# A change to a kernel

A Trainium2 kernel in raw Bass. Each change is traced through the code before it is run; then its result is given, and at the end why.

## The inputs

From the reference program:

~~~python
D_MODEL = 1024
BATCH = 1
SEQ = 256
DEPTH = 2
N_MIXERS = 2
N_META = 16
GDN_HEADS = 8
GDN_HEAD_DIM = 128
GDN_WIDTH = GDN_HEADS * GDN_HEAD_DIM
GDN_CONV = 4
CHUNK = 64
META_PAD = (-N_META) % CHUNK
SC_WIDTH = D_MODEL
SC_CONV = 3
D_FF = 2816
FFN_CONV = 3
N_LAYERS_A = (DEPTH + 1) // 2
N_LAYERS_B = DEPTH // 2
ALPHA = (2.0 * DEPTH) ** 0.25
BETA_INIT = (8.0 * DEPTH) ** -0.25
LN_EPS = 1e-5
RMS_EPS = 1e-6
L2_EPS = 1e-6
Q_BLOCK = 128
P_DIM = 256
MLA_HEADS = 8
MLA_NOPE = 64
MLA_ROPE = 32
MLA_V = 64
Q_LORA = 256
KV_LORA = 256
ROPE_BASE = 10000.0
SB_HEADS = 8
SB_DIM = 64
FOX_HEADS = 16
FOX_DIM = 64
D_FF_2 = ((-(-8 * D_MODEL // 3)) + 255) // 256 * 256
DEEPNORM_ALPHA = (2.0 * DEPTH) ** 0.25
DEEPNORM_BETA = (8.0 * DEPTH) ** -0.25
N_EVEN = (DEPTH + 1) // 2
N_ODD = DEPTH // 2
IN_A = Q_LORA + KV_LORA + MLA_ROPE
IN_B = 3 * SB_HEADS * SB_DIM
IN_C = 3 * FOX_HEADS * FOX_DIM + FOX_HEADS
MIX_A = MLA_HEADS * MLA_V + SB_HEADS * SB_DIM
def setup_inputs(seed=0):
    out = dict(first_inputs(seed))
    for name, value in second_inputs(seed + 1).items():
        if name != "x":
            out[name + "_2"] = value
    return out
def setup_inputs(seed=0):
    import zlib
    import numpy as np
    out = dict(_drawn_inputs(seed))
    spreads = {}
    factors = {'a_norm': 8.0, 'a_q_norm_2': 8.0, 'a_kv_norm_2': 8.0, 'ple_b_gate_2': 8.0}
    for name, (base, spread) in spreads.items():
        noise = np.random.default_rng([zlib.crc32(name.encode()), seed]).standard_normal(out[name].shape)
        drawn = base * np.exp(spread * noise) if base else spread * noise
        out[name] = __import__('jax').numpy.asarray(drawn.astype(out[name].dtype))
    for name, factor in factors.items():
        out[name] = (out[name] * factor).astype(out[name].dtype)
    return out
~~~

## The kernel

This version passes the check below. Parts that the changes do not touch are left out, as marked.

~~~python
from contextlib import ExitStack
import numpy as np
import concourse.bass as bass
from concourse import mybir
F32 = mybir.dt.float32
F32R = mybir.dt.float32r
ALU = mybir.AluOpType
ACT = mybir.ActivationFunctionType
AX = mybir.AxisListType.X
P = 128
D = 1024
KT = D // P
SEQ, META = 256, 16
L = SEQ + META
# ... lines 15 to 18 left out
PAD = CH - META
LP = L + PAD
NCH = LP // CH
NPAIR = 3
ALPHA = 4.0 ** 0.25
RING = 4
# ... lines 25 to 30 left out
U = {}
NU = 0
for _n, _c in _SIZES:
    U[_n] = NU
# ... lines 35 to 56 left out
def build(nc, w, h0, par, ca, cb, pin, out):
    with ExitStack() as ctx:
        sems = {}
        def S(name):
            if name not in sems:
                sems[name] = ctx.enter_context(nc.semaphore(name))
            return sems[name]
        def sb(name, shape, dt=F32, where=ctx):
            return where.enter_context(nc.sbuf_tensor(name, shape, dt))
        raw = sb("raw", [P, RING, D])
# ... lines 67 to 71 left out
        x_hi = sb("x_hi", [P, KT, L], F32R)
        x_lo = sb("x_lo", [P, KT, L], F32R)
        prm = sb("prm", [P, NPC])
        con = sb("con", [P, NCA])
        std = sb("std", [P, 2, LP])
        rstd = sb("rstd", [P, 2, LP])
        eps = sb("eps", [P, 2])
        warm = sb("warm", [P, 8])
        bank = [ctx.enter_context(nc.psum_tensor(f"bank{i}", [P, 512], F32)) for i in range(8)]
        acc, misc = bank[:4], bank[4:]
        def C(name, rows=slice(0, P), n=None):
            n = dict(_CONST_A)[name] if n is None else n
            return con[rows, CA[name]:CA[name] + n]
        def par_col(name, j):
            return prm[:, bass.ds(PC[name] + j, 1)] if not isinstance(j, int) else prm[:, PC[name] + j:PC[name] + j + 1]
        def col_sum(j, n):
            return con[:, CA["one_col"] + 15 - j:CA["one_col"] + 15 - j + n]
# ... lines 89 to 91 left out
        def kq_slot(i):
            return sq[:, :, :].rearrange("p a n -> p (a n)")[:, i * LP:i * LP + LP]
        kbg = flat(r, 4, 8, D).rearrange("p (a n) -> p a n", a=HEADS_A)
        eg_buf = flat(sq, 4, 8, D).rearrange("p (b n) -> p b n", b=2)
        with ExitStack() as gdn:
            kqv = sb("kqv", [P, 24, LP], where=gdn)
# ... lines 98 to 106 left out
            tok = sb("tok", [P, 14, NPAIR, 8], where=gdn)
# ... lines 108 to 115 left out
        p_hi = sb("p_hi", [P, 2, 2, SEQ], F32R)
        p_lo = sb("p_lo", [P, 2, 2, SEQ], F32R)
# ... lines 118 to 125 left out
        with ExitStack() as ple:
            pp = sb("pp", [P, KT, SEQ], where=ple)
        with ExitStack() as att:
            c_hi = sb("c_hi", [P, 4, SEQ], F32R, where=att)
            c_lo = sb("c_lo", [P, 4, SEQ], F32R, where=att)
            q_m = sb("q_m", [P, 8, SEQ], where=att)
            k_m = sb("k_m", [P, 8, SEQ], where=att)
            v_m = sb("v_m", [P, 2, 512], where=att)
# ... lines 134 to 147 left out
        def halves(t):
            return [slice(0, 64)] if t == 0 else [slice(0, 64), slice(64, 128)]
# ... lines 150 to 155 stand in the diff
            return t.rearrange("p a (b two n) -> p a b two n", two=2, n=1 << lv)[:, :, :, side, :]
        def chunk_of(c):
            t = (c + 1) // 2
            half = 0 if c == 0 else (c - 1) % 2
# ... lines 160 to 167 stand in the diff
                for b in range(RING):
                    sp.wait_ge(S("lo_ready"), i * RING + (b + 1))
                    sp.dma_start(raw[:, b, :], w[bass.ds(i * RING + (RING + b), 1)].rearrange("a p n -> (a p) n")
                                 ).then_inc(S(f"raw{b}"), 16)
            for u in range(RING + n * RING, NU):
                sp.wait_ge(S("lo_ready"), u - RING + 1)
                sp.dma_start(raw[:, u % RING, :], w[u]).then_inc(S(f"raw{u % RING}"), 16)
            for m in range(KT):
                sp.wait_ge(S("ple_h"), KT + m + 1)
                sp.dma_start(out[:, m, :], h[:, m, 0:SEQ]).then_inc(S("stored"), 16)
            sp.wait_ge(S("stored"), 16 * KT)
        def units(eng, u0, n, body):
            pre = RING if u0 < RING < n else 0
            full = (n - pre) // RING
            full = full if full > 1 else 0
            for b in range(pre):
                body(u0 + b, u0 + b, b)
            if full:
                with eng.Fori(0, full) as i:
                    for b in range(RING):
                        body(i * RING + (u0 + pre + b), u0 + pre + b, i * RING + (pre + b))
            for b in range(pre + full * RING, n):
                body(u0 + b, u0 + b, b)
# ... lines 191 to 193 left out
        def _(pe):
            x_sets = [0]
            def start_unit(u, s, wait_acc=True):
                pe.wait_ge(S("lo_ready"), u + 1)
                if wait_acc and s >= RING:
                    pe.wait_ge(S("acc_used"), u - (RING - 1))
# ... lines 200 to 203 left out
            def panels(u0, n, N, new_x=False):
                def body(u, s, j, x_before=None):
                    slot = s % RING
                    start_unit(u, s)
                    for k in range(KT):
                        if x_before is not None:
                            pe.wait_ge(S("x_ready"), x_before + k + 1)
                        c = slice(k * P, k * P + P)
                        mm = three(acc[slot][:, 0:N], w_hi[:, slot, c], w_lo[:, slot, c], x_hi[:, k, 0:N],
                                   x_lo[:, k, 0:N], k == 0, k == KT - 1)
                    mm.then_inc(S("unit_done"), 1)
                if new_x:
                    body(u0, u0, 0, KT * x_sets[0])
                    x_sets[0] += 1
                units(pe, u0 + new_x, n - new_x, body)
            def down(u0, N):
                pe.wait_ge(S("acc_used"), u0)
                pe.wait_ge(S("a_ready"), FT * (downs[0] + 1) + 2)
                def one(u, s, k, first, last):
                    slot = s % RING
                    pe.wait_ge(S("lo_ready"), u + 1)
                    xh, xl = at(a_hi, k, slice(0, N)), at(a_lo, k, slice(0, N))
                    for m in range(KT):
                        c = slice(m * P, m * P + P)
                        mm = three(bank[m][:, 0:N], w_hi[:, slot, c], w_lo[:, slot, c], xh, xl, first, last)
                    mm.then_inc(S("unit_done"), 1)
                for k in range(2):
                    one(u0 + k, u0 + k, k, k == 0, False)
                with pe.Fori(0, (FT - 6) // RING) as i:
                    for b in range(RING):
                        one(i * RING + (u0 + 2 + b), u0 + 2 + b, i * RING + (2 + b), False, False)
                for k in range(FT - 4, FT):
# ... lines 236 to 247 stand in the diff
                        mm = pe.matmul(misc[1][:, 0:N], C("ones"), sq[:, m, 0:N], start=(m == 0), stop=(m == KT - 1))
                mm.then_inc(S("ln_var"), 1)
# ... lines 250 to 274 stand in the diff
                    pe.wait_ge(S("g_diff"), t)
                pe.matmul(misc[0][:, :], C("half_ones"), flat(r, 0, 2, 512), start=True, stop=True).then_inc(S("g_row"), 1)
# ... lines 277 to 279 left out
                pe.matmul(misc[1][:, :], C("half_ones"), flat(r, 2, 4, 512), start=True, stop=True).then_inc(S("beta_row"), 1)
                if t:
                    pe.wait_ge(S("qk_ready"), t)
                for hd in range(HEADS_A):
                    for n, rows in enumerate(halves(t)):
                        cols = slice(PAIR_AT[t] + 64 * n, PAIR_AT[t] + 64 * n + 64)
                        pe.matmul(acc[0][rows, hd * CH:hd * CH + CH], kqv[:, hd, cols], kqv[:, hd, cols], start=True, stop=True)
                        mm = pe.matmul(acc[1][rows, hd * CH:hd * CH + CH], kqv[:, hd, cols], kqv[:, 8 + hd, cols], start=True, stop=True)
# ... lines 288 to 297 left out
            for lv in range(6):
                for t in range(NPAIR):
                    st = lv * NPAIR + t
                    if lv == 0:
                        pe.wait_ge(S("e_ready"), t + 1)
                        if t == 0:
                            pe.wait_ge(S("qk_ready"), NPAIR)
                    else:
                        pe.wait_ge(S("xy_ready"), st - NPAIR + 1)
# ... lines 307 to 355 left out
            for c in range(NCH):
                t, rows, cols = chunk_of(c)
                if c == 0:
                    pe.wait_ge(S("w_ready"), NCH)
                    pe.wait_ge(S("u_ready"), NPAIR)
# ... lines 361 to 378 left out
            for hd in range(HEADS_A):
                pe.wait_ge(S("o_sq"), hd + 1)
                mm = pe.matmul(misc[2][0:8, 0:N_MIX], col_sum(hd, 8), sq[:, hd, 0:N_MIX], start=(hd == 0), stop=(hd == HEADS_A - 1))
            mm.then_inc(S("o_sum"), 1)
            for hd in range(HEADS_A):
# ... lines 384 to 386 left out
                pe.matmul(misc[2 + hd % 2][:, 0:N_MIX], C("ones", slice(0, 8)), kqv[0:8, 16 + hd, 0:N_MIX], start=True, stop=True).then_inc(S("o_spread"), 1)
            panels(U["a_out"], 8, N_MIX, True)
            layer_norm(0, U["a_out"], N_MIX, False)
            panels(U["up0"], 2 * FT, N_MIX, True)
            down(U["down0"], N_FFN0)
            layer_norm(1, U["down0"], N_FFN0, True)
            panels(U["b_in"], 24, N_FFN0, True)
            panels(U["b_out"], 8, N_B, True)
            layer_norm(2, U["b_out"], N_B, False)
# ... lines 396 to 403 stand in the diff
                    slot = s % RING
                    pe.wait_ge(S("lo_ready"), s + 1)
                    for i in range(2):
                        for kk in range(2):
# ... lines 408 to 422 stand in the diff
                        c = slice(k * 512 + m * P, k * 512 + m * P + P)
# ... lines 424 to 441 stand in the diff
                pe.matmul(o[:, 0:128], kq[1][:, 0:P], kq[0][:, 0:P], start=True, stop=True)
                return pe.matmul(o[:, 128:384], kq[1][:, P:SEQ], kq[0][:, 0:SEQ], start=True, stop=True)
# ... lines 444 to 514 left out
            for pair in range(4):
# ... lines 516 to 520 left out
                for hd in heads:
                    pe.wait_ge(S("sb_att"), hd + 1)
                    rows = slice(64 * (hd % 2), 64 * (hd % 2) + 64)
                    ob = acc[pair]
                    if hd % 2 == 0:
                        pe.wait_ge(S("o_split"), pair + 1)
                    weights = probT[:, hd % 2, :]
                    pe.matmul(ob[rows, 0:256], v_s[:, 0, hd * 64:hd * 64 + 64], weights[:, 0:256], start=True, stop=False)
                    pe.matmul(ob[rows, 128:256], v_s[:, 1, hd * 64:hd * 64 + 64], weights[:, 256:384], start=False, stop=True).then_inc(S("pv_done"), 1)
            panels(U["m_out"], 8, SEQ, True)
            layer_norm(4, U["m_out"], SEQ, False)
# ... lines 532 to 549 stand in the diff
            mm.then_inc(S("dcum_turned"), 1)
            pe.wait_ge(S("dcum_copied"), 1)
            pe.wait_ge(S("acc_used"), U["f_out"])
            o_base[0] = 8
            softmax_heads(16, 8, scores_fox, lambda i, hd: v_f[:, i, hd // 8, (hd % 8) * 64:(hd % 8) * 64 + 64])
            panels(U["f_out"], 8, SEQ, True)
            layer_norm(6, U["f_out"], SEQ, False)
            ffn_and_ple(1, 7, U["up3"], U["down3"], U["proj1"], U["gate1"])
        @block.scalar
        def _(act):
            A = nc.scalar.activation
            def split(u, s):
                if isinstance(s, int) and s >= NU:
                    return
                slot = s % RING
                act.wait_ge(S(f"raw{slot}"), (u - slot) * 4 + 16 if not isinstance(u, int) else 16 * (u // RING + 1))
                if s >= RING:
                    act.wait_ge(S("unit_done"), u - (RING - 1))
                A(w_hi[:, slot, :], raw[:, slot, :], ACT.Copy).then_inc(S("hi_ready"), 1)
            def ahead(u, s):
                split(u + RING, s + RING)
            x_sets = [0]
            def layer_norm(n, N):
                A(warm[:, n:n + 1], eps[:, 0:1], ACT.Sqrt)
                for j in range(4):
                    act.wait_ge(S("ln_centred"), 4 * n + j + 1)
                    A(sq[:, 2 * j:2 * j + 2, 0:N], r[:, 2 * j:2 * j + 2, 0:N], ACT.Square).then_inc(S("ln_sq"), 1)
                act.wait_ge(S("ln_var"), n + 1)
                A(std[:, 0, 0:N], misc[1][:, 0:N], ACT.Sqrt, bias=eps[:, 0:1], scale=1.0 / D).then_inc(S("ln_std"), 1)
                for k in range(KT):
                    act.wait_ge(S("ln_scaled"), KT * n + k + 1)
                    A(x_hi[:, k, 0:N], r[:, k, 0:N], ACT.Identity, bias=par_col(f"ln_b{n}", k)).then_inc(S("x_hi"), 1)
                x_hi_n[0] += KT
            x_hi_n = [0]
# ... lines 584 to 594 stand in the diff
            act.wait_ge(S("unit_done"), 1)
            A(ba[:, PAD:LP], acc[U["ba"] % RING][:, 0:L], ACT.Copy).then_inc(S("ba_copied"), 1)
            ahead(U["ba"], U["ba"])
            def kqv_unit(u, s, j):
                c = conv_a[:, (s - U["kqv"]) % 2, :]
                act.wait_ge(S("unit_done"), u + 1)
                A(c, acc[s % RING][:, 0:L], ACT.Copy, scale=par_col("a_conv", j * 4 + 3)).then_inc(S("tap0"), 1)
                ahead(u, s)
                act.wait_ge(S("taps_done"), j + 1)
                A(at(kqv, j, slice(PAD, LP)), c, ACT.Silu).then_inc(S("kqv_silu"), 1)
            units(act, U["kqv"], 24, kqv_unit)
            def z_unit(u, s, j):
                act.wait_ge(S("unit_done"), u + 1)
# ... lines 608 to 622 stand in the diff
            A(tk(2), turned[:, :, 0:8], ACT.Exp, scale=-1.0).then_inc(S("tok_act"), 1)
            act.wait_ge(S("tok_dve"), 1)
            A(tk(4), tk(3), ACT.Abs).then_inc(S("tok_act"), 1)
            act.wait_ge(S("tok_act"), 2)
            A(tk(5), tk(4), ACT.Exp, scale=-1.0).then_inc(S("tok_act"), 1)
# ... lines 628 to 641 stand in the diff
                act.wait_ge(S("kv_turned"), t + 1)
                for g in range(2):
                    a = A(kT[:, t, 4 * g:4 * g + 4, :], bank[2 + g][:, :].rearrange("p (a n) -> p a n", a=4), ACT.Copy)
                a.then_inc(S("kT_ready"), 1)
            for t in range(NPAIR):
                for n, rows in enumerate(halves(t)):
                    c = 0 if t == 0 else 2 * t - 1 + n
                    act.wait_ge(S("w_done"), c + 1)
                    A(kqv[:, 16:24, CH * c:CH * c + CH], misc[n][:, :].rearrange("p (a n) -> p a n", a=8), ACT.Copy).then_inc(S("w_ready"), 1)
            for c in range(NCH):
# ... lines 652 to 654 left out
                A(eg_buf[:, c % 2, :], misc[2 + c % 2][:, :], ACT.Exp).then_inc(S("eg_exp"), 1)
            for c in range(NCH):
                t, rows, cols = chunk_of(c)
                act.wait_ge(S("o_done"), c + 1)
                A(kqv[:, 0:8, cols], misc[0][:, :].rearrange("p (a n) -> p a n", a=8), ACT.Copy).then_inc(S("o_copied"), 1)
            act.wait_ge(S("o_copied"), NCH)
            for hd in range(HEADS_A):
                A(sq[:, hd, 0:N_MIX], kqv[:, hd, LP - N_MIX:LP], ACT.Square).then_inc(S("o_sq"), 1)
            act.wait_ge(S("o_sum"), 1)
            A(std[0:8, 0, 0:N_MIX], misc[2][0:8, 0:N_MIX], ACT.Sqrt, bias=eps[0:8, 1:2], scale=1.0 / P).then_inc(S("o_std"), 1)
            act.wait_ge(S("o_rstd"), 1)
            for hd in range(HEADS_A):
                A(kqv[0:8, 16 + hd, 0:N_MIX], rstd[0:8, 0, 0:N_MIX], ACT.Copy, scale=con[0:8, CA["ident"] + hd:CA["ident"] + hd + 1]).then_inc(S("o_row"), 1)
            for hd in range(HEADS_A):
                act.wait_ge(S("o_gated"), hd + 1)
                A(x_hi[:, hd, 0:N_MIX], r[:, hd, 0:N_MIX], ACT.Copy).then_inc(S("x_hi"), 1)
# ... lines 671 to 674 left out
            def out_phase(u0, n):
                units(act, u0, n, lambda u, s, j: (act.wait_ge(S("unit_done"), u + 1), ahead(u, s)))
# ... lines 677 to 688 left out
            def up_phase(u0, N, conv):
                base = ups[0] * FT
                cbase = sum(up_conv[:ups[0]]) * FT
                def pair(u, s, j):
# ... lines 693 to 708 left out
                    A(at(a_hi, j, slice(0, M)), av[:, par, 0:M], ACT.Copy).then_inc(S("a_hi"), 1)
# ... lines 710 to 718 left out
            def b_tile(u, s, j):
                act.wait_ge(S("unit_done"), u + 1)
                act.wait_ge(S("b_cx"), j)
                A(av[:, 0, 0:N_FFN0], acc[s % RING][:, 0:N_FFN0], ACT.Copy).then_inc(S("b_c"), 1)
# ... lines 723 to 731 left out
            for k in range(4):
                A(x_hi[:, 2 * k:2 * k + 2, 0:N_B], r[:, 2 * k:2 * k + 2, 0:N_B], ACT.Copy).then_inc(S("x_hi"), 1)
            x_hi_n[0] += 4
            out_phase(U["b_out"], 8)
            layer_norm(2, N_B)
            up_phase(U["up1"], N_B, "f_conv1")
            down_phase(U["down1"])
            layer_norm(3, SEQ)
            act.wait_ge(S("p_in"), 16)
            A(p_hi[:, :, :, :], p_raw[:, :, :, :], ACT.Copy).then_inc(S("p_hi"), 1)
            for j in range(5):
                u = U["m_in"] + j
                act.wait_ge(S("unit_done"), u + 1)
# ... lines 745 to 750 stand in the diff
                act.wait_ge(S("unit_done"), u + 1)
                dst = (q_s if j < 4 else k_s)[:, j % 4, :]
                A(dst, acc[u % RING][:, 0:SEQ], ACT.Copy, scale=0.125 if j < 4 else 1.0).then_inc(S("acc_used"), 1)
                ahead(u, u)
            for j in range(4):
                u = U["m_sbv"] + j
                act.wait_ge(S("unit_done"), u + 1)
                ahead(u, u)
# ... lines 759 to 774 stand in the diff
            for m in range(4):
                A(k_m[0:64, 2 * m, :], acc[m][0:64, 0:SEQ], ACT.Copy)
                a = A(k_m[0:64, 2 * m + 1, :], acc[m][64:128, 0:SEQ], ACT.Copy)
            a.then_inc(S("acc_used"), 1)
# ... lines 779 to 786 stand in the diff
                    g = base + hd
                    act.wait_ge(S("sm_max"), g + 1)
# ... lines 789 to 791 left out
                    A(prob[:, pb, 0:128], smx[:, pb, 0:128], ACT.Exp, bias=stat[:, pb, 0, 0:1], accum_out=stat[:, pb, 1, 0:1])
                    A(prob[:, pb, 128:384], smx[:, pb, 128:384], ACT.Exp, bias=stat[:, pb, 0, 1:2],
# ... lines 794 to 797 left out
            def after(g, hd, ob):
# ... lines 799 to 801 left out
                A(probT[:, g % 2, :], misc[2 + hd % 2][:, 0:384], ACT.Copy).then_inc(S("sm_turned_copied"), 1)
# ... lines 803 to 806 left out
            def o_high(m, ob, pvs):
                act.wait_ge(S("pv_done"), pvs)
                A(x_hi[:, ob + m, 0:SEQ], acc[m % 4][:, 0:SEQ], ACT.Copy).then_inc(S("x_hi"), 1)
            softmax_heads(8, 0, 0)
            def sb_exp(hd):
# ... lines 812 to 815 left out
                A(smx[:, pb, :], smx[:, pb, :], ACT.Exp, scale=-1.0).then_inc(S("sb_exp"), 1)
            def sb_ln(hd):
                act.wait_ge(S("sb_exp"), hd + 1)
                A(smx[:, hd % 2, :], smx[:, hd % 2, :], ACT.Ln, bias=1.0).then_inc(S("sb_ln"), 1)
            def sb_att(hd):
# ... lines 821 to 823 left out
                A(probT[:, hd % 2, :], sb_log[:, hd % 2, :], ACT.Exp).then_inc(S("sb_att"), 1)
# ... lines 825 to 840 left out
            layer_norm(4, SEQ)
            def ffn_and_ple(i, n, up, dn, proj, gate):
                up_phase(up, SEQ, None)
                down_phase(dn)
                layer_norm(n, SEQ)
                for j in range(2):
                    u = proj + j
                    act.wait_ge(S("unit_done"), u + 1)
# ... lines 849 to 855 stand in the diff
                    u = gate + m
                    act.wait_ge(S("unit_done"), u + 1)
                    if m >= 2:
                        act.wait_ge(S("ple_h"), KT * i + m - 1)
                    A(sl[:, m % 2, 0:SEQ], acc[u % RING][:, 0:SEQ], ACT.Sigmoid, bias=par_col(f"ple_b{i}", m)).then_inc(S("acc_used"), 1)
# ... lines 861 to 864 left out
            for k in range(4):
                A(x_hi[:, 2 * k:2 * k + 2, 0:SEQ], h[:, 2 * k:2 * k + 2, 0:SEQ], ACT.Copy).then_inc(S("x_hi"), 1)
# ... lines 867 to 869 left out
            A(fl[0:16, 0, :], acc[u % RING][0:16, 0:SEQ], ACT.Identity, bias=prm[0:16, PC["b_f"]:PC["b_f"] + 1]).then_inc(S("acc_used"), 1)
            ahead(u, u)
            for j in range(16):
# ... lines 873 to 875 left out
                A(dst, acc[u % RING][:, 0:SEQ], ACT.Copy, scale=0.125 if j < 8 else 1.0).then_inc(S("acc_used"), 1)
                ahead(u, u)
            act.wait_ge(S("acc_used"), U["f_f"] + 1)
            A(fl[0:16, 1, :], fl[0:16, 0, :], ACT.Abs).then_inc(S("f_act"), 1)
            act.wait_ge(S("f_act"), 1)
            A(fl[0:16, 1, :], fl[0:16, 1, :], ACT.Exp, scale=-1.0).then_inc(S("f_act"), 1)
            act.wait_ge(S("f_act"), 2)
            A(fl[0:16, 1, :], fl[0:16, 1, :], ACT.Ln, bias=1.0).then_inc(S("f_act"), 1)
            for g in range(2):
# ... lines 885 to 888 left out
                A(v_f[:, 0, g, :], acc[0][:, :], ACT.Copy).then_inc(S("acc_used"), 2)
                A(v_f[:, 1, g, :], acc[1][:, :], ACT.Copy).then_inc(S("acc_used"), 2)
# ... lines 891 to 898 left out
        def _(dve):
# ... lines 900 to 902 left out
            def split(u, s):
                if s >= NU:
                    return
                slot = s % RING
                dve.wait_ge(S("hi_ready"), u + 1)
                V.tensor_tensor(w_lo[:, slot, :], raw[:, slot, :], w_hi[:, slot, :].bitcast(F32), ALU.subtract).then_inc(S("lo_ready"), 1)
            def ahead(u, s):
                split(u + RING, s + RING)
            def x_low(src, N, step):
                for k in range(0, KT, step):
                    x_hi_n[0] += 1
                    dve.wait_ge(S("x_hi"), x_hi_n[0] + 0)
                    a = V.tensor_tensor(x_lo[:, k:k + step, 0:N], src[:, k:k + step, 0:N], x_hi[:, k:k + step, 0:N].bitcast(F32), ALU.subtract)
                    a.then_inc(S("x_ready"), step)
            def layer_norm(n, N):
                dve.wait_ge(S("ln_sum"), n + 1)
                mean = misc[0][:, 0:N].unsqueeze(1).to_broadcast([P, 2, N])
                for j in range(4):
                    t = r[:, 2 * j:2 * j + 2, 0:N]
                    V.scalar_tensor_tensor(out=t, in0=mean, scalar=-1.0 / D, in1=t, op0=ALU.mult, op1=ALU.add).then_inc(S("ln_centred"), 1)
                dve.wait_ge(S("ln_std"), n + 1)
                V.reciprocal(rstd[:, 0, 0:N], std[:, 0, 0:N]).then_inc(S("ln_rstd"), 1)
                dve.wait_ge(S("ln_rstd"), n + 1)
                for k in range(KT + 1):
                    if k < KT:
                        dve.wait_ge(S("ln_sq"), 4 * n + k // 2 + 1)
                        V.scalar_tensor_tensor(out=r[:, k, 0:N], in0=r[:, k, 0:N], scalar=par_col(f"ln_g{n}", k), in1=rstd[:, 0, 0:N], op0=ALU.mult, op1=ALU.mult).then_inc(S("ln_scaled"), 1)
                    if k >= 1:
                        m = k - 1
                        x_hi_n[0] += 1
                        dve.wait_ge(S("x_hi"), x_hi_n[0])
                        V.scalar_tensor_tensor(out=x_lo[:, m, 0:N], in0=r[:, m, 0:N], scalar=par_col(f"ln_b{n}", m), in1=x_hi[:, m, 0:N].bitcast(F32), op0=ALU.add, op1=ALU.subtract).then_inc(S("x_ready"), 1)
                dve.wait_ge(S("ln_h"), KT * (n + 1))
            V.memset(eps[:, 0:1], 1e-5)
# ... lines 937 to 945 stand in the diff
            dve.wait_ge(S("ba_copied"), 1)
            dve.sem_inc(S("acc_used"), 1)
            ahead(U["ba"], U["ba"])
            def kqv_unit(u, s, j):
                a, c = acc[s % RING], conv_a[:, (s - U["kqv"]) % 2, :]
                dve.wait_ge(S("tap0"), j + 1)
                for n in range(1, 4):
                    if n > 1:
                        dve.wait_ge(S("taps"), j * 2 + (n - 1))
                    v = V.scalar_tensor_tensor(out=c[:, n:L], in0=a[:, 0:L - n], scalar=par_col("a_conv", j * 4 + (3 - n)), in1=c[:, n:L], op0=ALU.mult, op1=ALU.add)
                    v.then_inc(S("taps" if n < 3 else "taps_done"), 1)
                dve.wait_ge(S("taps_done"), j + 1)
# ... lines 958 to 967 stand in the diff
            def link(ins):
                chain[0] += 1
# ... lines 970 to 972 left out
            dve.wait_ge(S("tok_act"), 1)
            V.tensor_tensor(tk(3), turned[:, :, 32:40], dtb, ALU.add).then_inc(S("tok_dve"), 1)
            link(V.tensor_scalar(tk(2), tk(2), 1.0, None, ALU.add))
            link(V.reciprocal(tk(0), tk(2)))
            link(V.tensor_scalar(tok[:, 0, 0, :], tok[:, 0, 0, :], C("live0"), None, ALU.mult))
            dve.wait_ge(S("tok_act"), 5)
            dve.wait_ge(S("tok_dve"), 1)
            link(V.scalar_tensor_tensor(out=tk(1), in0=tk(3), scalar=0.0, in1=tk(6), op0=ALU.max, op1=ALU.add))
# ... lines 981 to 989 stand in the diff
            link(V.tensor_copy(tk(8), gc))
            V.tensor_copy(tk(13), gl).then_inc(S("tok_dve"), 1)
            dve.wait_ge(S("tok_dve"), 2)
            V.tensor_tensor(tk(10), tk(13), tk(8), ALU.subtract).then_inc(S("tok_dve"), 1)
# ... lines 994 to 999 stand in the diff
                return x.unsqueeze(2).to_broadcast([P, HEADS_A, CH])
            def over_heads(x):
                return x.unsqueeze(1).to_broadcast([P, HEADS_A, CH])
            bk = lambda a, rows=slice(0, P): a[rows, :].rearrange("p (a n) -> p a n", a=8)
            for t in range(NPAIR):
# ... lines 1005 to 1007 left out
                V.tensor_tensor(spread, over_chunk(tok[:, 1, t, :]), over_heads(C("tri64")), ALU.mult).then_inc(S("g_spread"), 1)
                if t:
                    dve.wait_ge(S("beta_row"), t)
                V.tensor_tensor(spread_b, over_chunk(tok[:, 0, t, :]), over_heads(C("eye64")), ALU.mult).then_inc(S("beta_spread"), 1)
                dve.wait_ge(S("g_row"), t + 1)
                V.tensor_tensor(T[:, t], bk(misc[0]), over_chunk(tok[:, 8, t, :]), ALU.subtract).then_inc(S("g_diff"), 1)
# ... lines 1014 to 1021 left out
                dve.sem_inc(S("qk_ready"), 1)
                dve.wait_ge(S("beta_row"), t + 1)
                link(V.tensor_tensor(E[pr, t], bk(misc[1], pr), E[pr, t], ALU.mult))
                V.tensor_tensor(E[pr, t], E[pr, t], C("strict", pr).unsqueeze(1).to_broadcast([pr.stop, HEADS_A, CH]), ALU.mult).then_inc(S("e_ready"), 1)
# ... lines 1026 to 1133 left out
            def up_phase(u0, N, conv):
                base = ups[0] * FT
                cbase = sum(up_conv[:ups[0]]) * FT
                def pair(u, s, j):
# ... lines 1138 to 1152 left out
                    dve.sem_inc(S("acc_used"), 2)
# ... lines 1154 to 1163 left out
            def b_tile(u, s, j):
# ... lines 1165 to 1179 left out
                dve.sem_inc(S("acc_used"), 3)
# ... lines 1181 to 1190 left out
            dve.wait_ge(S("p_hi"), 1)
            V.tensor_tensor(p_lo[:, :, :, :], p_raw[:, :, :, :], p_hi[:, :, :, :].bitcast(F32), ALU.subtract).then_inc(S("p_split"), 1)
            rope_rows, swap_rows = slice(64, 96), slice(96, 128)
            ropes = [0]
            def rope(dst, ps):
                n = ropes[0]
                a, b = rope_t[rope_rows, 0, :], rope_t[rope_rows, 1, :]
                V.tensor_tensor(a, ps[swap_rows, 0:SEQ], CBv("rope", swap_rows), ALU.mult)
                V.tensor_tensor(b, ps[rope_rows, 0:SEQ], CBv("rope", rope_rows), ALU.mult).then_inc(S("rope_parts"), 1)
                dve.wait_ge(S("rope_parts"), n + 1)
                ropes[0] += 1
                return V.tensor_tensor(dst, a, b, ALU.add)
            dve.wait_ge(S("con_b_in"), 16)
            for j in range(5):
                u = U["m_in"] + j
                dve.wait_ge(S("unit_done"), u + 1)
                if j < 4:
                    dve.wait_ge(S("c_sq"), j + 1)
                    V.tensor_copy(r[:, j, 0:SEQ], acc[u % RING][:, 0:SEQ]).then_inc(S("acc_used"), 1)
                else:
                    rope(rope_t[rope_rows, 0, :], acc[u % RING]).then_inc(S("acc_used"), 1)
# ... lines 1212 to 1219 stand in the diff
                V.reciprocal(sd, sd).then_inc(S("c_rstd"), 1)
                dve.wait_ge(S("c_rstd"), j + 1)
                for m in range(2):
                    V.scalar_tensor_tensor(out=r[:, 4 + 2 * j + m, 0:SEQ], in0=r[:, 2 * j + m, 0:SEQ], scalar=par_col("q_norm" if j == 0 else "kv_norm", m), in1=sd, op0=ALU.mult, op1=ALU.mult).then_inc(S("c_normed"), 1)
            for j in range(4):
# ... lines 1225 to 1235 stand in the diff
                dve.sem_inc(S("acc_used"), 1)
                ahead(u, u)
            ahead(U["m_ukn"], U["m_ukn"])
            ahead(U["m_ukv"], U["m_ukv"])
            dve.wait_ge(S("k_rope"), 1)
            dve.sem_inc(S("m_ready"), 1)
            def softmax_heads(n, base, scale, mask, ob, dcum):
                for hd in range(n + 1):
                    g = base + hd
                    pb = g % 2
                    if hd < n:
# ... lines 1247 to 1250 left out
                        if dcum is None:
                            V.scalar_tensor_tensor(out=s, in0=misc[hd % 2][:, 0:384], scalar=scale, in1=mask, op0=ALU.mult, op1=ALU.add).then_inc(S("sm_masked"), 1)
# ... lines 1253 to 1260 left out
                    if hd >= 1:
                        g, pb = g - 1, (g - 1) % 2
                        dve.wait_ge(S("sm_exp"), g + 1)
                        V.reciprocal(stat[:, pb, 1, :], stat[:, pb, 1, :]).then_inc(S("sm_recip"), 1)
# ... lines 1265 to 1270 left out
            def o_low(m, ob):
                x_hi_n[0] += 1
                dve.wait_ge(S("x_hi"), x_hi_n[0])
                V.tensor_tensor(x_lo[:, ob + m, 0:SEQ], acc[m % 4][:, 0:SEQ], x_hi[:, ob + m, 0:SEQ].bitcast(F32), ALU.subtract).then_inc(S("o_split"), 1)
# ... lines 1275 to 1332 left out
        def _(pool):
            pool.sem_inc(S("a_ready"), 2)
            def layer_norm(n, N):
                for k in range(KT):
                    pool.wait_ge(S("ln_scaled"), KT * n + k + 1)
                    nc.gpsimd.tensor_scalar(h[:, k, 0:N], r[:, k, 0:N], par_col(f"ln_b{n}", k), None, ALU.add).then_inc(S("ln_h"), 1)
# ... lines 1339 to 1355 left out
def _constants():
# ... lines 1357 to 1391 left out
    rope = np.zeros((P, SEQ), np.float32)
# ... lines 1393 to 1400 left out
def _stream(v):
# ... lines 1402 to 1406 left out
    def panels(name, m, first=0, step=1):
        for j in range(m.shape[1] // P):
            panel(U[name] + first + step * j, m[:, j * P:j * P + P])
# ... lines 1410 to 1436 left out
    rope = np.zeros((D, P), np.float32)
# ... lines 1438 to 1483 left out
def kernel(**inputs):
# ... lines 1485 to 1487 left out
    tokens = np.concatenate([v["meta"], v["x"][0]], 0)
# ... lines 1489 to 1503 left out
~~~

## The check

Each version is built for the chip and then run in the instruction-level simulator with its race detector on. The run must end, and the outputs must be finite and agree with the reference within bounds. A version can fail by a data race, a semaphore race, a deadlock, NaN or inf, wrong values, a read of memory that it has not written, or a refusal by the build. The simulator fills memory that was never written with NaN and refuses most reads of bytes that still belong to an earlier tile.

## Change 1, to the kernel above

~~~diff
--- before.py
+++ after.py
@@ -150,6 +150,9 @@
         def rows_of(t):
             return slice(0, 64) if t == 0 else slice(0, P)
         PAIR_AT = [0, CH, 3 * CH]
+        def proj_out(gate, j):
+            pair = (acc[(gate + 2) % RING], acc[(gate + 3) % RING]) if j == 0 else (misc[2], misc[3])
+            return [pair[m // 2][:, (m % 2) * SEQ:(m % 2) * SEQ + SEQ] for m in range(4)]
         def blocks(t, lv, side):
             return t.rearrange("p (b two n) -> p b two n", two=2, n=1 << lv)[:, :, side, :]
         def head_blocks(t, lv, side):
@@ -160,8 +163,9 @@
             return t, slice(64 * half, 64 * half + 64), slice(CH * c, CH * c + CH)
         @block.sync
         def _(sp):
+            sp.dma_start(raw[:, 0, :], w[0]).then_inc(S("raw0"), 16)
             sp.dma_start(h[:, :, :], h0).then_inc(S("h0_in"), 16)
-            for u in range(RING):
+            for u in range(1, RING):
                 sp.dma_start(raw[:, u, :], w[u]).then_inc(S(f"raw{u}"), 16)
             n = (NU - RING) // RING
             with sp.Fori(0, n) as i:
@@ -236,12 +240,13 @@
                     one(u0 + k, u0 + k, k, False, k == FT - 1)
                 downs[0] += 1
             downs = [0]
-            def layer_norm(n, u0, N, from_down):
+            def layer_norm(n, u0, N, from_down, between=lambda: None):
                 order = [4, 5, 6, 7, 0, 1, 2, 3] if from_down else list(range(KT))
                 for j, m in enumerate(order):
                     pe.wait_ge(S("acc_used"), u0 + (j + 1 if not from_down or j < KT - 1 else FT))
                     mm = pe.matmul(misc[0][:, 0:N], C("ones"), r[:, m, 0:N], start=(j == 0), stop=(j == KT - 1))
                 mm.then_inc(S("ln_sum"), 1)
+                between()
                 for j in range(4):
                     pe.wait_ge(S("ln_sq"), 4 * n + j + 1)
                     for m in (2 * j, 2 * j + 1):
@@ -250,25 +255,27 @@
             panels(U["ba"], 1, L, True)
             panels(U["kqv"], 24, L)
             pe.wait_ge(S("con_in"), 16)
-            for j in range(16):
-                pe.wait_ge(S("kq_sq"), j + 1)
-                pe.matmul(misc[1][0:16, 0:LP], col_sum(j, 16), kq_slot(j % 2), start=(j == 0), stop=(j == 15)).then_inc(S("kq_sum"), 1)
-            panels(U["z"], 8, L)
             pe.wait_ge(S("ba_copied"), 1)
             for t in range(NPAIR):
                 mm = pe.transpose(misc[0][:, t * 64:t * 64 + 64], ba[0:64, PAIR_AT[t]:PAIR_AT[t] + P], C("ident", slice(0, 64), 64))
             mm.then_inc(S("ba_turned"), 1)
+            for i in range(4):
+                panels(U["z"] + i, 1, L)
+                for j in range(4 * i, 4 * i + 4):
+                    pe.wait_ge(S("kq_sq"), j + 1)
+                    pe.matmul(misc[1][0:16, 0:LP], col_sum(j, 16), kq_slot(j % 6), start=(j == 0), stop=(j == 15)).then_inc(S("kq_sum"), 1)
+            pe.wait_ge(S("g_ready"), 1)
+            for t in range(NPAIR):
+                pe.matmul(misc[3][:, t * 8:t * 8 + 8], C("half_tri"), tok[:, 1, t, :], start=True, stop=True)
+                mm = pe.matmul(misc[3][:, 24 + t * 8:32 + t * 8], C("half_ones"), tok[:, 1, t, :], start=True, stop=True)
+            mm.then_inc(S("g_col"), 1)
+            panels(U["z"] + 4, 4, L)
             for j in range(16):
                 pe.wait_ge(S("kq_row"), j + 1)
                 if j >= 2:
                     pe.wait_ge(S("kq_normed"), j - 1)
                 pe.matmul(misc[1 + j % 2][:, 0:LP], C("ones", slice(0, 16)), kq_slot(2 + j % 4)[0:16, :], start=True, stop=True).then_inc(S("kq_spread"), 1)
             pe.wait_ge(S("kq_normed"), 16)
-            pe.wait_ge(S("g_ready"), 1)
-            for t in range(NPAIR):
-                pe.matmul(misc[3][:, t * 8:t * 8 + 8], C("half_tri"), tok[:, 1, t, :], start=True, stop=True)
-                mm = pe.matmul(misc[3][:, 24 + t * 8:32 + t * 8], C("half_ones"), tok[:, 1, t, :], start=True, stop=True)
-            mm.then_inc(S("g_col"), 1)
             for t in range(NPAIR):
                 pe.wait_ge(S("g_spread"), t + 1)
                 if t:
@@ -396,8 +403,8 @@
             panels(U["up1"], 2 * FT, N_B, True)
             down(U["down1"], N_FFN1)
             layer_norm(3, U["down1"], SEQ, True)
-            def tokens(u0, tiles, xh, xl, groups):
-                pe.wait_ge(S("acc_used"), u0)
+            def tokens(u0, tiles, xh, xl, banks, left=0):
+                pe.wait_ge(S("acc_used"), u0 - left)
                 n = tiles // 2
                 for j in range(n):
                     s = u0 + j
@@ -408,15 +415,15 @@
                             k = 2 * j + kk
                             wc = slice(kk * 512, kk * 512 + 512)
                             tk = slice(i * P, i * P + P)
-                            o = acc[i][:, 0:512]
+                            o = banks[i][:, 0:512]
                             f, l = k == 0, k == tiles - 1
                             pe.matmul(o, xh[:, k, tk], w_hi[:, slot, wc], start=f, stop=False)
                             pe.matmul(o, xl[:, k, tk], w_hi[:, slot, wc], start=False, stop=False)
                             mm = pe.matmul(o, xh[:, k, tk], w_lo[:, slot, wc], start=False, stop=l)
                     mm.then_inc(S("unit_done"), 1)
-            def four(u, xh, xl, banks):
+            def four(u, xh, xl, banks, left=0):
                 slot = u % RING
-                pe.wait_ge(S("acc_used"), u)
+                pe.wait_ge(S("acc_used"), u - left)
                 pe.wait_ge(S("lo_ready"), u + 1)
                 for m in range(4):
                     for k in range(2):
@@ -424,18 +431,18 @@
                         mm = three(banks[m][:, 0:SEQ], w_hi[:, slot, c], w_lo[:, slot, c], xh[:, k, 0:SEQ], xl[:, k, 0:SEQ], k == 0, k == 1)
                 mm.then_inc(S("unit_done"), 1)
             panels(U["m_in"], 5, SEQ, True)
-            panels(U["m_sbqk"], 8, SEQ)
-            tokens(U["m_sbv"], KT, x_hi, x_lo, 1)
             for j in range(4):
                 pe.wait_ge(S("c_sq"), j + 1)
                 mm = pe.matmul(misc[j // 2][:, 0:SEQ], C("ones"), sq[:, j, 0:SEQ], start=(j % 2 == 0), stop=(j % 2 == 1))
                 if j % 2:
                     mm.then_inc(S("c_sum"), 1)
+            panels(U["m_sbqk"], 8, SEQ)
+            tokens(U["m_sbv"], KT, x_hi, x_lo, acc)
             pe.wait_ge(S("c_ready"), 4)
             four(U["m_uq"], c_hi, c_lo, acc)
-            four(U["m_uq"] + 1, c_hi, c_lo, acc)
-            four(U["m_ukn"], c_hi[:, 2:4, :], c_lo[:, 2:4, :], acc)
-            tokens(U["m_ukv"], 2, c_hi[:, 2:4, :], c_lo[:, 2:4, :], 1)
+            four(U["m_uq"] + 1, c_hi, c_lo, misc, 1)
+            four(U["m_ukn"], c_hi[:, 2:4, :], c_lo[:, 2:4, :], acc, 1)
+            tokens(U["m_ukv"], 2, c_hi[:, 2:4, :], c_lo[:, 2:4, :], misc, 1)
             def scores_mla(hd):
                 o = misc[hd % 2]
                 kq = (k_m[0:96, hd, :], q_m[0:96, hd, :])
@@ -532,18 +539,17 @@
             def ffn_and_ple(i, n, up, dn, proj, gate):
                 panels(up, 2 * FT, SEQ, True)
                 down(dn, SEQ)
-                layer_norm(n, dn, SEQ, True)
-                pe.wait_ge(S("p_split"), 1)
-                for j in range(2):
-                    slot = (proj + j) % RING
-                    four(proj + j, p_hi[:, i], p_lo[:, i], acc)
-                pe.wait_ge(S("acc_used"), gate)
+                def project(j):
+                    pe.wait_ge(S("p_split"), 1)
+                    four(proj + j, p_hi[:, i], p_lo[:, i], proj_out(gate, j), j)
+                layer_norm(n, dn, SEQ, True, lambda: project(0))
+                project(1)
                 panels(gate, 8, SEQ, True)
             ffn_and_ple(0, 5, U["up2"], U["down2"], U["proj0"], U["gate0"])
             panels(U["f_f"], 1, SEQ, True)
             panels(U["f_qk"], 16, SEQ)
             for g in range(2):
-                tokens(U["f_v"] + 4 * g, KT, x_hi, x_lo, 1)
+                tokens(U["f_v"] + 4 * g, KT, x_hi, x_lo, acc)
             pe.wait_ge(S("dcum"), 1)
             for i in range(2):
                 mm = pe.transpose(misc[0][:, i * 16:i * 16 + 16], fl[0:16, 3, i * P:i * P + P], C("ident", slice(0, 16), 16))
@@ -584,11 +590,12 @@
             act.dma_start(prm[:, :], par).then_inc(S("prm_in"), 16)
             act.dma_start(con[:, :], ca).then_inc(S("con_in"), 16)
             act.wait_ge(S("eps_set"), 1)
+            split(0, 0)
             act.wait_ge(S("h0_in"), 16)
             for k in range(4):
                 A(x_hi[:, 2 * k:2 * k + 2, :], h[:, 2 * k:2 * k + 2, :], ACT.Copy).then_inc(S("x_hi"), 1)
             x_hi_n[0] += 4
-            for u in range(RING):
+            for u in range(1, RING):
                 split(u, u)
             act.wait_ge(S("prm_in"), 16)
             act.wait_ge(S("zeroed"), 1)
@@ -608,15 +615,6 @@
                 A(at(z_gate, j), acc[s % RING][:, OFF_MIX:L], ACT.Silu).then_inc(S("acc_used"), 1)
                 ahead(u, s)
             act.wait_ge(S("acc_used"), U["z"])
-            act.wait_ge(S("kqv_silu"), 24)
-            for j in range(16):
-                if j >= 2:
-                    act.wait_ge(S("kq_sum"), j - 1)
-                A(kq_slot(j % 2), kqv[:, j, :], ACT.Square).then_inc(S("kq_sq"), 1)
-            units(act, U["z"], 4, z_unit)
-            act.wait_ge(S("kq_sum"), 16)
-            A(std[0:16, 0, :], misc[1][0:16, 0:LP], ACT.Sqrt, bias=eps[0:16, 1:2]).then_inc(S("kq_std"), 1)
-            units(act, U["z"] + 4, 4, lambda u, s, j: z_unit(u, s, j + 4))
             tk = lambda i: tok[:, i, :, :]
             turned = misc[0][:, 0:192].rearrange("p (t c) -> p t c", t=3)
             act.wait_ge(S("ba_turned"), 1)
@@ -628,14 +626,25 @@
             act.wait_ge(S("tok_act"), 3)
             A(tk(6), tk(5), ACT.Ln, bias=1.0).then_inc(S("tok_act"), 1)
             A(tok[:, 7, 0, :], prm[:, PC["a_log"]:PC["a_log"] + 8], ACT.Exp).then_inc(S("tok_act"), 1)
+            act.wait_ge(S("kqv_silu"), 24)
+            for i in range(4):
+                for j in range(4 * i, 4 * i + 4):
+                    if j >= 6:
+                        act.wait_ge(S("kq_sum"), j - 5)
+                    A(kq_slot(j % 6), kqv[:, j, :], ACT.Square).then_inc(S("kq_sq"), 1)
+                z_unit(U["z"] + i, U["z"] + i, i)
+            act.wait_ge(S("kq_sum"), 16)
+            A(std[0:16, 0, :], misc[1][0:16, 0:LP], ACT.Sqrt, bias=eps[0:16, 1:2]).then_inc(S("kq_std"), 1)
+            act.wait_ge(S("tok_dve"), 3)
+            A(tok[:, 9, :, :], tok[:, 8, :, :], ACT.Exp).then_inc(S("tok_act"), 1)
+            A(tok[:, 11, :, :], tok[:, 10, :, :], ACT.Exp).then_inc(S("tok_act"), 1)
+            for i in range(4, 8):
+                z_unit(U["z"] + i, U["z"] + i, i)
             act.wait_ge(S("kq_rstd"), 1)
             for j in range(16):
                 if j >= 4:
                     act.wait_ge(S("kq_spread"), j - 3)
                 A(kq_slot(2 + j % 4)[0:16, :], rstd[0:16, 0, :], ACT.Copy, scale=con[0:16, CA["ident"] + j:CA["ident"] + j + 1]).then_inc(S("kq_row"), 1)
-            act.wait_ge(S("tok_dve"), 3)
-            A(tok[:, 9, :, :], tok[:, 8, :, :], ACT.Exp).then_inc(S("tok_act"), 1)
-            A(tok[:, 11, :, :], tok[:, 10, :, :], ACT.Exp).then_inc(S("tok_act"), 1)
             for t in range(NPAIR):
                 act.wait_ge(S("g_diff2"), t + 1)
                 A(T[:, t], T[:, t], ACT.Exp).then_inc(S("decay"), 1)
@@ -745,6 +754,12 @@
                 if j < 4:
                     A(sq[:, j, 0:SEQ], acc[u % RING][:, 0:SEQ], ACT.Square).then_inc(S("c_sq"), 1)
                 ahead(u, u)
+            for j in range(2):
+                act.wait_ge(S("c_sum"), j + 1)
+                A(std[:, j, 0:SEQ], misc[j][:, 0:SEQ], ACT.Sqrt, bias=eps[:, 1:2], scale=1.0 / 256).then_inc(S("c_std"), 1)
+            for j in range(4):
+                act.wait_ge(S("c_normed"), j + 1)
+                A(c_hi[:, j, :], r[:, 4 + j, 0:SEQ], ACT.Copy).then_inc(S("c_hi"), 1)
             act.wait_ge(S("acc_used"), U["m_sbqk"])
             for j in range(8):
                 u = U["m_sbqk"] + j
@@ -759,16 +774,10 @@
             A(v_s[:, 0, :], acc[0][:, :], ACT.Copy).then_inc(S("acc_used"), 2)
             A(v_s[:, 1, :], acc[1][:, :], ACT.Copy).then_inc(S("acc_used"), 2)
             for j in range(2):
-                act.wait_ge(S("c_sum"), j + 1)
-                A(std[:, j, 0:SEQ], misc[j][:, 0:SEQ], ACT.Sqrt, bias=eps[:, 1:2], scale=1.0 / 256).then_inc(S("c_std"), 1)
-            for j in range(4):
-                act.wait_ge(S("c_normed"), j + 1)
-                A(c_hi[:, j, :], r[:, 4 + j, 0:SEQ], ACT.Copy).then_inc(S("c_hi"), 1)
-            for j in range(2):
                 u = U["m_uq"] + j
                 act.wait_ge(S("unit_done"), u + 1)
                 for m in range(4):
-                    A(q_m[0:64, 4 * j + m, :], acc[m][0:64, 0:SEQ], ACT.Copy).then_inc(S("q_nope"), 1)
+                    A(q_m[0:64, 4 * j + m, :], (acc, misc)[j][m][0:64, 0:SEQ], ACT.Copy).then_inc(S("q_nope"), 1)
                 ahead(u, u)
             u = U["m_ukn"]
             act.wait_ge(S("unit_done"), u + 1)
@@ -779,8 +788,8 @@
             ahead(u, u)
             u = U["m_ukv"]
             act.wait_ge(S("unit_done"), u + 1)
-            A(v_m[:, 0, :], acc[0][:, :], ACT.Copy)
-            A(v_m[:, 1, :], acc[1][:, :], ACT.Copy).then_inc(S("acc_used"), 1)
+            A(v_m[:, 0, :], misc[0][:, :], ACT.Copy)
+            A(v_m[:, 1, :], misc[1][:, :], ACT.Copy).then_inc(S("acc_used"), 1)
             ahead(u, u)
             def softmax_heads(n, base, ob):
                 for hd in range(n):
@@ -849,7 +858,7 @@
                     if i == 1 and j == 0:
                         act.wait_ge(S("ple_h"), KT)
                     for m in range(4):
-                        a = A(pp[:, 4 * j + m, :], acc[m][:, 0:SEQ], ACT.Copy)
+                        a = A(pp[:, 4 * j + m, :], proj_out(gate, j)[m], ACT.Copy)
                     a.then_inc(S("acc_used"), 1)
                     ahead(u, u)
                 for m in range(KT):
@@ -937,9 +946,10 @@
             V.memset(eps[:, 1:2], 1e-6).then_inc(S("eps_set"), 1)
             V.memset(ba[:, 0:PAD], 0.0)
             V.memset(kqv[:, :, 0:PAD], 0.0).then_inc(S("zeroed"), 1)
+            split(0, 0)
             dve.wait_ge(S("h0_in"), 16)
             x_low(h, L, 2)
-            for u in range(RING):
+            for u in range(1, RING):
                 split(u, u)
             dve.wait_ge(S("prm_in"), 16)
             dve.wait_ge(S("con_in"), 16)
@@ -958,10 +968,6 @@
                 dve.sem_inc(S("acc_used"), 1)
                 ahead(u, s)
             units(dve, U["kqv"], 24, kqv_unit)
-            units(dve, U["z"], 4, lambda u, s, j: ahead(u, s))
-            dve.wait_ge(S("kq_std"), 1)
-            V.reciprocal(rstd[0:16, 0, :], std[0:16, 0, :]).then_inc(S("kq_rstd"), 1)
-            units(dve, U["z"] + 4, 4, lambda u, s, j: ahead(u, s))
             tk = lambda i: tok[:, i, :, :]
             turned = misc[0][:, 0:192].rearrange("p (t c) -> p t c", t=3)
             chain = [0]
@@ -981,9 +987,9 @@
             link(V.scalar_tensor_tensor(out=tk(1), in0=tk(1), scalar=-1.0, in1=tok[:, 7, 0, :].unsqueeze(1).to_broadcast([P, 3, 8]), op0=ALU.mult, op1=ALU.mult))
             V.tensor_scalar(tok[:, 1, 0, :], tok[:, 1, 0, :], C("live0"), None, ALU.mult).then_inc(S("g_ready"), 1)
             dve.wait_ge(S("g_ready"), 1)
-            for j in range(16):
-                dve.wait_ge(S("kq_spread"), j + 1)
-                V.scalar_tensor_tensor(out=kqv[:, j, :], in0=kqv[:, j, :], scalar=1.0 if j < 8 else float(P) ** -0.5, in1=misc[1 + j % 2][:, 0:LP], op0=ALU.mult, op1=ALU.mult).then_inc(S("kq_normed"), 1)
+            units(dve, U["z"], 4, lambda u, s, j: ahead(u, s))
+            dve.wait_ge(S("kq_std"), 1)
+            V.reciprocal(rstd[0:16, 0, :], std[0:16, 0, :]).then_inc(S("kq_rstd"), 1)
             dve.wait_ge(S("g_col"), 1)
             gc = misc[3][:, 0:24].rearrange("p (t c) -> p t c", t=3)
             gl = misc[3][:, 24:48].rearrange("p (t c) -> p t c", t=3)
@@ -994,6 +1000,10 @@
             dve.wait_ge(S("tok_dve"), 3)
             dve.wait_ge(S("tok_act"), 7)
             link(V.tensor_tensor(tk(12), tk(0), tk(9), ALU.mult))
+            units(dve, U["z"] + 4, 4, lambda u, s, j: ahead(u, s))
+            for j in range(16):
+                dve.wait_ge(S("kq_spread"), j + 1)
+                V.scalar_tensor_tensor(out=kqv[:, j, :], in0=kqv[:, j, :], scalar=1.0 if j < 8 else float(P) ** -0.5, in1=misc[1 + j % 2][:, 0:LP], op0=ALU.mult, op1=ALU.mult).then_inc(S("kq_normed"), 1)
             spread = flat(r, 0, 2, 512).rearrange("p (a n) -> p a n", a=8)
             spread_b = flat(r, 2, 4, 512).rearrange("p (a n) -> p a n", a=8)
             def over_chunk(x):
@@ -1212,8 +1222,6 @@
                     dve.wait_ge(S("acc_used"), u + 1)
                     V.tensor_copy(k_m[rope_rows, :, :], rope_t[rope_rows, 0, :].unsqueeze(1).to_broadcast([32, 8, SEQ])).then_inc(S("k_rope"), 1)
                 ahead(u, u)
-            for j in range(12):
-                ahead(U["m_sbqk"] + j, U["m_sbqk"] + j)
             for j in range(2):
                 dve.wait_ge(S("c_std"), j + 1)
                 sd = std[:, j, 0:SEQ]
@@ -1225,11 +1233,13 @@
                 dve.wait_ge(S("c_hi"), j + 1)
                 dve.wait_ge(S("c_normed"), j + 1)
                 V.tensor_tensor(c_lo[:, j, :], r[:, 4 + j, 0:SEQ], c_hi[:, j, :].bitcast(F32), ALU.subtract).then_inc(S("c_ready"), 1)
+            for j in range(12):
+                ahead(U["m_sbqk"] + j, U["m_sbqk"] + j)
             for j in range(2):
                 u = U["m_uq"] + j
                 dve.wait_ge(S("unit_done"), u + 1)
                 for m in range(4):
-                    a = rope(q_m[rope_rows, 4 * j + m, :], acc[m])
+                    a = rope(q_m[rope_rows, 4 * j + m, :], (acc, misc)[j][m])
                     a.then_inc(S("q_rope"), 1)
                     dve.wait_ge(S("q_rope"), 4 * j + m + 1)
                 dve.wait_ge(S("q_nope"), 4 * j + 4)
~~~

### Trace

1. The diff, in order:
 - `proj_out`: maps the projection outputs to `acc[(gate+2)%4]`, `acc[(gate+3)%4]`, or to `misc[2..3]`.
 - sync: `raw0` is loaded before `h0`.
 - PE `layer_norm`: gains the `between` hook.
 - PE layer 0: transposes into `misc[0]` move up, z units interleave with the `kq_sq` sums on six slots, `g_col` moves up.
 - `tokens` gains `banks` and `left`; `four` gains `left`.
 - PE MLA: c sums precede `m_sbqk`; `m_uq+1` and `m_ukv` use `misc`, and those two and `m_ukn` have `left=1`.
 - PE `ffn_and_ple`: `project(0)` inside the norm, `project(1)` after it.
 - ACT: `split(0,0)` early, token work and squares reordered, c work before sbqk, reads from `misc`/`proj_out`.
 - DVE: `split(0,0)` early, token work before the z units, normalisation later, c work before twelve `ahead` calls, rope from `misc`.

2. Start. ACT `split(0,0)` waits `raw0 >= 16`, then raises `hi_ready` to 1; DVE waits `hi_ready >= 1` and raises `lo_ready` to 1. Both later loop over units 1 to 3. ACT waits for `eps_set` first, and DVE raises it before its split. Neither split needs h0. No cycle and no skipped count.

3. Can the six square slots overrun or be overwritten early? LP = 320, so slot 5 ends at 1920; slots 2 to 5 were already addressed by `kq_slot(2 + j % 4)`. ACT trip j=6 waits `kq_sum >= 1` (slot 0 read), j=11 waits 6, j=15 waits 10. PE makes sums 1-4 after z0, 5-8 after z1, 9-12 after z2, and each needs only squares already issued. `kq_row` reuses slots 2-5 only after ACT's `kq_sum >= 16`. Closed.

4. Can the interleaved z units stall? With ba=0, kqv=1..24, z=25..32, as the sizes imply, DVE's kqv `ahead` splits up to unit 28, so z0 to z3 are ready. ACT's token work needs `ba_turned`, which PE now issues before z. DVE reaches `g_ready` from `tok_act` 1 and 5, both raised before ACT's squares. PE takes `g_ready` after sum 16 and raises `g_col`; ACT raises `kq_std` after sum 16; DVE takes `kq_std`, then `g_col`, then raises `tok_dve` to 3; ACT raises `tok_act` to 7; DVE then splits onward. PE z4 (29) needs `lo_ready >= 30`, given by DVE's first four `ahead` calls, and `acc_used >= 26`, given by z0. The chain runs through.

5. Banks in this part: sums in `misc[1]`, transposes in `misc[0]`, `g_col` in `misc[3]`, spreads in `misc[1]` and `misc[2]`. The first spread into `misc[1]` waits on `kq_row`, behind `kq_rstd`, behind ACT's Sqrt of the sums. z writes `acc`, so its `start` cannot clear the sum's bits: the Trainium skill's PSUM page bounds that clearing to one bank and its written quadrants.

6. Projection. `four(proj)` waits `acc_used >= proj`, after all of down has been consumed. With gate = proj+2, gate unit 0 writes `acc[gate%4]`, gate unit 2 waits `acc_used >= gate-1 = proj+1`, and unit 3 waits `gate = proj+2`, so both acc banks are drained first. `project(1)` writes only `misc[2..3]`, away from the norm's `misc[0..1]`. The increments for these two units come from ACT alone, so `left=1` counts unambiguously. Two outputs share a bank, but the first group has finished before the second starts. Closed.

7. c work. PE raises `c_sum` before sbqk; sbqk units 0 to 3 were split by the m_in `ahead` calls. DVE reads `r[:, 0..3]` after its own copies: in the j=4 branch `dve.wait_ge(S("acc_used"), u + 1)` covers them. `c_ready` reaches 4 without needing sbqk. Closed.

8. Now the `left=1` waits in MLA. Let q = U["m_uq"], with ukn = q+2, ukv = q+3. After `m_sbv`, `acc_used` = q.
 - `four(q, acc)` waits q.
 - `four(q+1, misc, 1)` waits q.
 - `four(q+2, acc, 1)` waits q+1.
 - `tokens(q+3, misc, 1)` waits q+2.
 The last is meant to say that unit q+1 is out of `misc`. Who raises the counter? Units q and q+1: DVE, after four ropes and `q_nope`, by `dve.sem_inc(S("acc_used"), 1)`. Unit q+2: ACT, by `a.then_inc(S("acc_used"), 1)` after the k_m copies.

9. Is ACT's increment ordered after DVE's second? ACT finishes its q+1 copies, runs `ahead`, waits `unit_done >= q+3`, copies `acc` into `k_m` and increments. It has no wait on `q_rope` or `acc_used` there. PE reached ukn on `acc_used >= q+1`, met by DVE's first increment alone. So DVE's increment for q+1 and ACT's for q+2 are unordered.

10. Might weights impose the order? DVE's last `ahead` in the twelve is for q-1, which splits unit q+3. Thus `lo_ready` is q+4 before any rope, and both ukn (q+3) and ukv (q+4) are met. ACT's `ahead(q+1)` splits q+5 needing `raw`, whose DMA waits `lo_ready >= q+2`, and `unit_done >= q+2`: neither depends on the second ropes. Nothing printed closes it.

11. The count by hand: DVE first inc gives q+1. One order: DVE second inc, q+2. The other: ACT's ukn inc gives q+2 while DVE still reads `misc[0..3]` rows 64-127 for q+1. PE's ukv wait passes, and its matmuls with `start` write `misc[0]` and `misc[1]` over all 128 rows. In the old code ukn waited for q+2 itself, so ACT's increment always came after both DVE ones. The new wait therefore admits different increments, with a `misc` overwrite behind it.

12. `m_ukv` is now read from `misc[0..1]` before the MLA scores write `misc[hd % 2]`; the PE wait before the scores is left out, so nothing rests on it.

13. Weighing: startup, layer 0 and projection close. The fault is the shared `acc_used` at `tokens(U["m_ukv"], ..., misc, 1)`. The usual timing may well let DVE finish first, which leaves values right, yet a race detector that judges order should object to the ambiguous wait. The data race on `misc` is its consequence, so the forecast is the semaphore race.

Verdict before the run: it fails with a semaphore race (chance of passing: 10 in 100).

### Result

The version failed with a data race.

~~~text
PsumBankConflict: PSUM bank conflict (core 0): PE WRITE(bank4) and the earlier DVE READ(bank4) both use PSUM bank 4, partitions 64-95, and nothing orders them: the earlier instruction is DVE instruction #816 and engine PE is only synchronized with DVE instructions through #813.
Prior Instruction I-10686 : DVE TensorTensor out=[dt.float32@rope_t_set+33024:[[512, 32], [1, 256]]] in=[dt.float32@bank4_set+32768:[[512, 32], [1, 256]], dt.float32@con_b_set+263936:[[4096, 32], [1, 256]]] op=AluOpType.mult  update:S[rope_parts]++1
Current Instruction I-4094 :  PE Matmult wait:S[lo_ready]>=226 out=[dt.float32@bank4_set:[[512, 128], [1, 512]]] in=[dt.float32r@w_hi_set+1024:[[4096, 128], [1, 512]], dt.float32r@c_hi_set+512:[[1024, 128], [1, 128]]] start_tensor_calc=True stop_tensor_calc=False tile_size=(128, 128) tile_position=(0, 0) 
~~~

## Trying a fix

Steps 9 and 11 found this: `bank4` is `misc[0]`, `lo_ready` >= 226 marks `m_ukv` as unit 225, and DVE #816 is a rope read of `m_uq + 1`. Here ACT's `m_ukn` increment is made to follow both DVE increments; a wait on another semaphore would leave `acc_used` ambiguous.

~~~diff
--- before.py
+++ after.py
@@ -782,4 +782,5 @@
             u = U["m_ukn"]
             act.wait_ge(S("unit_done"), u + 1)
+            act.wait_ge(S("acc_used"), U["m_ukn"])
             for m in range(4):
                 A(k_m[0:64, 2 * m, :], acc[m][0:64, 0:SEQ], ACT.Copy)
~~~

The count reaches `U["m_ukn"]` only by DVE's two increments, each after its ropes and `q_nope`, so the `m_ukv` wait now proves `misc` free. ACT has already issued the copies and the `ahead` calls that DVE needs, so no cycle forms, and `m_ukn` may still overlap the second ropes. The remaining risk is the left-out wait before the MLA scores, which must cover ACT's reads of `misc[0]` and `misc[1]`; likely it counts through `m_ukv`. Chance of passing: 84 in 100.

The patched version passed the check.

The pass confirms that with `act.wait_ge(S("acc_used"), U["m_ukn"])` the unit's wait holds until the second ropes are done; the patched version was not run on a chip. It cures the fault and gives up an overlap: ACT's eight `k_m` copies now wait for those ropes, though for this cure only the increment had to. "A wait on another semaphore would leave `acc_used` ambiguous" is too broad. It holds for a wait by ACT on `q_rope`, which DVE raises before its second `acc_used` increment. It does not hold for a wait by ACT on a semaphore that DVE raises after that increment. "Likely it counts through `m_ukv`" was a guess at left-out lines.

## Why change 1 failed

The deciding rule comes from the code: a count that two engines raise does not name which increment arrived, so a wait on it protects a read only when every set of increments that can reach the count includes one that follows that read.

In the passing kernel unit `m_uq + 1` used `acc`, and `m_ukn` itself waited for both DVE increments before ACT could add its own.

A chip is exposed too: the Trainium skill's PSUM page says a TensorE write meeting a VectorE read in one bank and quadrant raises an error and mostly returns wrong data.

The trace in hindsight. Steps 8 to 11 reached the cause. The weak step is 13. It ranked the ambiguous wait as a fault reported by itself and called the `misc` overwrite "its consequence", assuming without support that the detector would object at the wait. The run reported the bank access instead.

The printed code already held the pair: `rope` reads `misc[m]` on rows 64 to 127, and `tokens(U["m_ukv"], 2, ..., misc, 1)` writes `misc[0]` on all 128 rows. Step 11 had named exactly this, so the data race could have been the forecast.

Step 13 also said that the usual timing "may well let DVE finish first". That was not counted: the second set of ropes costs DVE twelve operations with waits between them, against one unit of matmuls and eight ACT copies. The patched version passed, and no second fault showed.

To carry over. When a wait on a counter raised by several engines is lowered, list every set of increments that can reach the new count, and check that the wait is not left ambiguous between them and that each set includes one that follows the read being protected. If one does not, name the unordered pair of memory accesses, because the check may report that pair and not the wait.
